# A change to a kernel

A Trainium2 kernel in Tile. Each change is traced through the code before it is run; then its result is given, and at the end why.

## The inputs

From the reference program:

~~~python
D_MODEL = 1024
BATCH = 1
SEQ = 256
DEPTH = 1
N_HEADS = 8
QK_NOPE_DIM = 64
QK_ROPE_DIM = 32
V_HEAD_DIM = 64
Q_LORA_RANK = 384
KV_LORA_RANK = 256
ROPE_BASE = 10000.0
Q_BLOCK = 128
QK_DIM = QK_NOPE_DIM + QK_ROPE_DIM
ATTN_WIDTH = N_HEADS * V_HEAD_DIM
CONV_CHANNELS = 512
CONV_KERNEL = 31
N_GROUPS = 4
EXPERTS_PER_GROUP = 8
TOP_K_IN_GROUP = 2
D_EXPERT = 128
EPS = 1e-6
SPLIT_POINTS = tuple(int(v) for v in np.cumsum([Q_LORA_RANK, KV_LORA_RANK, QK_ROPE_DIM, 2 * CONV_CHANNELS]))
IN_COLS = Q_LORA_RANK + KV_LORA_RANK + QK_ROPE_DIM + 2 * CONV_CHANNELS + 2 * D_MODEL
DEPTH_2 = 2
CHUNK = 64
N_MIXERS = 2
GDN_QK_HEADS = 8
GDN_V_HEADS = 16
GDN_HEAD_DIM = 128
GDN_QK_WIDTH = GDN_QK_HEADS * GDN_HEAD_DIM
GDN_V_WIDTH = GDN_V_HEADS * GDN_HEAD_DIM
GDN_CONV_CH = 2 * GDN_QK_WIDTH + GDN_V_WIDTH
GDN_IN_WIDTH = GDN_CONV_CH + GDN_V_WIDTH + 2 * GDN_V_HEADS
CONV_WIDTH = 4
FOX_HEADS = 16
FOX_HEAD_DIM = 64
FOX_WIDTH = FOX_HEADS * FOX_HEAD_DIM
def setup_inputs(seed=0):
    out = dict(first_inputs(seed))
    for name, value in second_inputs(seed + 1).items():
        if name != "x":
            out[name + "_2"] = value
    return out
def setup_inputs(seed=0):
    import zlib
    import numpy as np
    out = dict(_drawn_inputs(seed))
    spreads = {}
    factors = {'ada_b': 3.096,
     'norm1_g': 8.0,
     'norm2_g': 5.966,
     'q_norm_g': 8.0,
     'kv_norm_g': 8.0,
     'conv_b': 8.0,
     'conv_ln_g': 8.0,
     'conv_ln_b': 8.0,
     'router_group_b': 8.0,
     'router_expert_b': 8.0,
     'final_norm_g': 2.706,
     'ada_b_2': 3.192,
     'a_norm_w_2': 3.118,
     'b_qn_w_2': 8.0,
     'b_kn_w_2': 8.0,
     'b_f_bias_2': 27.64}
    for name, (base, spread) in spreads.items():
        noise = np.random.default_rng([zlib.crc32(name.encode()), seed]).standard_normal(out[name].shape)
        drawn = base * np.exp(spread * noise) if base else spread * noise
        out[name] = __import__('jax').numpy.asarray(drawn.astype(out[name].dtype))
    for name, factor in factors.items():
        out[name] = (out[name] * factor).astype(out[name].dtype)
    return out
~~~

## The kernel

This version passes the check below. Parts that the changes do not touch are left out, as marked.

~~~python
import math
from contextlib import ExitStack
import numpy as np
import concourse.bacc as bacc
import concourse.bass as bass
import concourse.tile as tile
from concourse import mybir
from concourse.bass_utils import run_bass_kernel_spmd
F = mybir.dt.float32
R = mybir.dt.float32r
B16 = mybir.dt.bfloat16
I32 = mybir.dt.int32
AF = mybir.ActivationFunctionType
OP = mybir.AluOpType
AX = mybir.AxisListType
PSUM = bass.MemoryType.PSUM
ET = mybir.EngineType
MANUAL = {ET.PE, ET.DVE, ET.Activation, ET.SP, ET.Pool}
S, D = 256, 1024
EPS = 1e-6
NEG = -1e30
def bcast(ap2d, parts):
    return bass.AP(tensor=ap2d.tensor, offset=ap2d.offset, ap=[[0, parts]] + [list(p) for p in ap2d.ap])
class Job:
    def __init__(self, load, body):
        self.load, self.body = load, body
        self.todo = self.gen = None
class Feed:
    def __init__(self):
        self.q, self.late, self.sides, self.hook = [], [], [], None
        self.ahead, self.due = 3, 0.0
    def add(self, *jobs):
        self.q += jobs
        self.prime()
    def later(self, fn, us=0.0):
        self.late.append([us, fn])
    def side(self, gen, rate):
        self.sides.append([gen, rate, 0.0])
    def active(self, gen):
        return any(s[0] is gen for s in self.sides)
    def exhaust(self, gen):
        for _ in gen:
            pass
        self.sides = [s for s in self.sides if s[0] is not gen]
    def prepare(self):
        for step in self.q[0].todo or ():
            step()
        self.q[0].todo = []
    def drain(self):
        while self.late:
            self.late.pop(0)[1]()
    def prime(self):
        for j in self.q[:self.ahead]:
            if j.todo is None:
                j.todo = j.load()
    def _step(self):
        j = self.q[0]
        while j.todo:
            j.todo.pop(0)()
        if j.gen is None:
            j.gen = j.body()
        try:
            c = next(j.gen)
        except StopIteration:
            self.q.pop(0)
            self.prime()
            return 0.0
        if len(self.q) > 1 and self.q[1].todo:
            self.q[1].todo.pop(0)()
        for e in self.late:
            e[0] -= c
        while any(e[0] <= 0 for e in self.late):
# ... lines 73 to 81 stand in the diff
        if self.hook:
            self.hook(c)
        return c
    def run(self, us):
        self.due += us
        while self.due > 0 and self.q:
            self.due -= self._step()
        self.due = min(self.due, 0.0)
    def finish(self, j=None):
        while self.q and (j is None or j in self.q):
            self._step()
        if not self.q:
            self.drain()
            for s in list(self.sides):
                self.exhaust(s[0])
class Kern:
    def __init__(self, tc, ctx, inp, out, taps=None):
        self.tc, self.nc, self.ctx, self.inp, self.out, self.taps = tc, tc.nc, ctx, inp, out, taps
        self.const = ctx.enter_context(tc.tile_pool(name="const", bufs=1))
        self.wp = ctx.enter_context(tc.tile_pool(name="weights", bufs=1))
        self.sm = ctx.enter_context(tc.tile_pool(name="small", bufs=2))
        self.res = ctx.enter_context(tc.tile_pool(name="resid", bufs=1))
        self.ps = ctx.enter_context(tc.tile_pool(name="psum", bufs=1, space=PSUM))
        self.NR, self.NH = 4, 4
        self.feed = Feed()
    def tap(self, name, ap, rearr=None):
        if self.taps is None or name not in self.taps:
            return
        shape = list(ap.shape)
        o = self.nc.dram_tensor("tap_" + name, shape, F, kind="ExternalOutput").ap()
        if ap.dtype != F:
            ap = ap.bitcast(F)
        self.nc.gpsimd.dma_start(o, ap)
    def pmm(self):
        return self.ps.tile([128, 512], F, name="mm", bufs=3)
    def ptp(self):
        return self.ps.tile([128, 512], F, name="tp", bufs=5)
    def constants(self):
        nc, c = self.nc, self.const
        jp = c.tile([128, 128], F, name="jp")
        nc.gpsimd.iota(jp, pattern=[[1, 128]], base=0, channel_multiplier=-1,
                       allow_small_or_imprecise_dtypes=True)
        self.ident = c.tile([128, 128], F, name="ident")
        nc.vector.tensor_scalar(self.ident, jp, 0.0, None, op0=OP.is_equal)
        self.identb = c.tile([128, 128], B16, name="identb")
        nc.vector.tensor_scalar(self.identb, jp, 0.0, None, op0=OP.is_equal)
        self.trile = c.tile([128, 128], F, name="trile")
        nc.vector.tensor_scalar(self.trile, jp, 0.0, None, op0=OP.is_ge)
        self.tribf = c.tile([128, 128], B16, name="tribf")
        nc.vector.tensor_scalar(self.tribf, jp, 0.0, None, op0=OP.is_gt)
        self.neglow = c.tile([128, 128], F, name="neglow")
        nc.vector.tensor_scalar(self.neglow, jp, 0.0, NEG, op0=OP.is_lt, op1=OP.mult)
        self.causb = c.tile([128, 128], B16, name="causb")
        nc.vector.tensor_scalar(self.causb, jp, 0.0, NEG, op0=OP.is_gt, op1=OP.mult)
        self.onesb = c.tile([128, 128], B16, name="onesb")
        nc.vector.memset(self.onesb, 1.0)
        self.ones = c.tile([128, 128], F, name="ones")
        nc.vector.memset(self.ones, 1.0)
        self.pexp = c.tile([128, 1], F, name="pexp")
        nc.vector.memset(self.pexp, -0.5)
        pid = c.tile([128, 1], I32, name="pid")
        nc.gpsimd.iota(pid, pattern=[[0, 1]], base=0, channel_multiplier=1)
        p32 = c.tile([128, 1], I32, name="p32")
        nc.vector.tensor_scalar(p32, pid, 31, None, op0=OP.bitwise_and)
# ... lines 146 to 183 left out
    def wpieces(self, w2d, ka, kb, n0, n):
# ... lines 185 to 188 left out
        for k0 in range(ka, kb, kper):
# ... lines 190 to 192 left out
            pieces.append(pc)
# ... lines 194 to 204 left out
        def step(i):
# ... lines 206 to 211 left out
        return pieces, [step(i) for i in range(len(units) + 1)]
# ... lines 213 to 317 left out
    def ada_load(self, w2d, ci, early=False, tiles=None):
        wv = w2d.rearrange("(p j) n -> p j n", j=8)
        out = []
        for hf in range(2):
# ... lines 322 to 329 left out
            out.append(v)
# ... lines 331 to 403 left out
    def rstd_parts(self, ss, n):
        t = self.sm.tile([128, 2], F, name="ssq")
        self.nc.vector.reduce_sum(t, ss, axis=AX.X)
# ... lines 407 to 472 left out
    def softmax_pt(self, sc, kts, scale, pool):
# ... lines 474 to 478 left out
        for t in range(n):
            nc.vector.reduce_max(mx[:, t:t + 1], sc[t], axis=AX.X)
# ... lines 481 to 493 left out
    def rope_tables(self, keep, tmp):
# ... lines 495 to 533 left out
        for _ in range(4):
            q = 2.0 ** (math.floor(math.log2(rem)) - 11)
            piece = math.floor(rem / q) * q
            pieces.append(piece)
# ... lines 538 to 540 left out
        for nm, off, cst in (("sin", 0.0, 0.0), ("cos", 0.25, math.pi / 2)):
# ... lines 542 to 556 left out
            outs.append(o)
# ... lines 558 to 574 left out
    def block1a(self):
        nc, tc, inp = self.nc, self.tc, self.inp
        const = self.const
        with tc.tile_pool(name="p1", bufs=1) as pool:
            def U(name, tag, *shape, dt=F):
                return pool.tile([128] + list(shape), dt, name=name, tag=tag, bufs=1)
            aw = inp["ada_w"][0]
            with tc.manual_schedule(engines={ET.PE, ET.Activation, ET.SP}):
                crep = self.cond_column(inp["c"], "crep1")
                braw = self.vec_load([inp["ada_b"][0].rearrange("(r c) -> r c", c=128),
# ... lines 585 to 591 left out
                h = (U("h_hi", "H0", 8, 256, dt=R), U("h_lo", "H1", 8, 256, dt=R))
                pa = [self.ada_part(crep, aw, 0, early=True)]
                xn = self.normed(x, pool, "xn", 1024, tag="XQ", bufs=1)
                for hf in range(2):
# ... lines 596 to 598 left out
                    pa.append(self.ada_part(crep, aw, 2 + hf, early=True))
# ... lines 600 to 629 left out
            with tc.manual_schedule(engines={ET.PE}):
                self.block1_rest(pool, U, x, h, crep, ql, kvl, vraw, craw)
        return x
    def block1_rest(self, pool, U, x, h, crep, ql, kvl, vraw, craw):
        nc, inp, const, feed = self.nc, self.inp, self.const, self.feed
# ... lines 635 to 655 left out
        def ukv(i):
            def ev(p):
                pv = p.rearrange("p t (h e) -> p t h e", h=2)
                for t in range(2):
                    nc.scalar.activation(k[:, t, 2 * i:2 * i + 2, 0:64], pv[:, t, :, 0:64], AF.Copy)
                    nc.vector.tensor_copy(v[:, t, 2 * i:2 * i + 2, :], pv[:, t, :, 64:128])
# ... lines 662 to 667 left out
        feed.finish(gq)
# ... lines 669 to 677 left out
        feed.finish(gk)
        kn = self.normed(kvl[:, :, 0:256], pool, "kn", 256, tag="T3", bufs=1)
        self.rope_tables(pool, U("ropetmp", "G1", 8, 256))
        feed.finish(gb0)
        qT += self.to_feat(qn, 3, pool, "qT", qg, tags=("T1", "T2"))[:2]
        feed.finish(ga0)
# ... lines 684 to 712 left out
        def hook(us):
            due[0] += us * self.CONV_RATE
            while due[0] >= 1:
                due[0] -= 1
                next(conv, None)
        feed.hook = hook
        q = U("q", "XQ", 2, 768)
        feed.finish(guq[2])
# ... lines 721 to 725 left out
        v = U("v", "T0", 2, 8, 64)
# ... lines 727 to 732 left out
        gates = [U(f"gates{i}", f"G{i}", 8, 256) for i in range(2)]
# ... lines 734 to 736 left out
        for n, c0 in (("b2s", 3072), ("sc2s", 4096)):
            bst[n] = const.tile([128, 8], F, name="bias_" + n)
            nc.scalar.dma_start(bst[n], inp["ada_b"][0, c0:c0 + 1024].rearrange("(p j) -> p j", j=8))
# ... lines 740 to 751 left out
        feed.finish(ga1)
# ... lines 753 to 755 left out
        ah = U("ah", "T1", 4, 256, dt=R)
        al = U("al", "T2", 4, 256, dt=R)
# ... lines 758 to 796 left out
        yh = U("yh", "H0", 8, 256, dt=R)
        yl = U("yl", "H1", 8, 256, dt=R)
        uh = U("u_hi", "T4", 4, 256, dt=R)
        ul = U("u_lo", "T5", 4, 256, dt=R)
# ... lines 801 to 815 left out
        gt1 = U("gt1r", "T0", 1024)
# ... lines 817 to 829 left out
        feed.hook = None
# ... lines 831 to 837 left out
        sq = U("csq", "T3", 4, 256)
# ... lines 839 to 841 left out
        feed.run(3.6)
# ... lines 843 to 850 left out
        feed.run(3.6)
# ... lines 852 to 857 left out
        feed.finish(last)
# ... lines 859 to 867 left out
        feed.finish()
        self.tap("x1", x)
    def staged(self, n, stages, us):
        m = len(stages)
        for r in range(n + m - 1):
            for j in range(m):
                if 0 <= r - j < n:
                    stages[j](r - j)
                    self.feed.run(us)
# ... lines 877 to 891 left out
    def ffn2(self, pool, nt, hid, dn):
# ... lines 893 to 899 left out
        for n in range(2):
# ... lines 901 to 911 left out
            out.append((yh, yl))
# ... lines 913 to 958 left out
    def dyn_index(self, pool, j, tag):
# ... lines 960 to 966 left out
        nc.vector.reduce_sum(r[:, 0:1], ind, axis=AX.X)
        nc.vector.reduce_sum(r[:, 1:2], i2, axis=AX.X)
# ... lines 969 to 973 left out
    def dyn_load(self, idxs, tile):
# ... lines 975 to 978 left out
        gv = inp["expert_w_gate"].rearrange("l g e (p j) f -> (l g e p) (j f)", j=8)
        uv = inp["expert_w_up"].rearrange("l g e (p j) f -> (l g e p) (j f)", j=8)
        dv = inp["expert_w_down"].rearrange("l g e f d -> (l g e f) d")
        for j, idx in enumerate(idxs):
            for dst, src in ((gu[j][:, 0, :], gv), (gu[j][:, 1, :], uv), (dd[:, j, :], dv)):
# ... lines 984 to 997 left out
    def moe(self, x):
        nc, tc, inp, feed = self.nc, self.tc, self.inp, self.feed
        with tc.tile_pool(name="p2", bufs=1, reuse_waits="tile") as pool:
            def T(name, *shape, dt=F):
                return pool.tile([128] + list(shape), dt, name=name)
# ... lines 1003 to 1049 left out
            with tc.manual_schedule(engines={ET.PE}):
                feed.add(*self.ada_gt2)
                feed.finish()
# ... lines 1053 to 1077 left out
                feed.finish(ada[0])
                def first_max(src, m, n, name):
# ... lines 1080 to 1084 left out
                    nc.vector.reduce_max(mr, eq, axis=AX.X)
# ... lines 1086 to 1090 left out
                nc.vector.reduce_max(gm, gl, axis=AX.X)
# ... lines 1092 to 1099 left out
                for t in range(2):
                    nc.vector.tensor_tensor(lm[:, t], ev4[:, t], ohg[:, t, :, None].to_broadcast([128, 4, 8]),
                                            OP.mult)
                    nc.vector.reduce_sum(es_[:, t], lm[:, t].rearrange("p g e -> p e g"), axis=AX.X)
                m1 = T("m1", 2)
                nc.vector.reduce_max(m1, es_, axis=AX.X)
# ... lines 1106 to 1109 left out
                nc.vector.reduce_max(mx2, e2, axis=AX.X)
# ... lines 1111 to 1122 left out
                nc.vector.reduce_sum(gs, ge, axis=AX.X)
# ... lines 1124 to 1164 left out
                for i in range(2):
# ... lines 1166 to 1168 left out
                    nc.vector.reduce_sum(s_, pr_, axis=AX.X)
                    slots.append(s_)
# ... lines 1171 to 1173 left out
                feed.finish()
# ... lines 1175 to 1231 left out
    def join(self, U, acc, x, mid=None):
        nc = self.nc
        gf = U("gfin", "M0", 1024)
        self.row(self.gfin, gf)
        ss = self.sm.tile([128, 2, 2, 2], F, name="jss", bufs=1)
        xg = U("xg", "P0", 2, 1024)
        junk = U("jjunk", "M1", 2, 1024, dt=B16)
# ... lines 1239 to 1262 left out
        xn = self.scaled(xg, r2, U("xn", "P1", 2, 1024))
# ... lines 1264 to 1284 left out
        for d in (15, 13, 11, 9, 7, 5, 3):
            nc.vector.scalar_tensor_tensor(t[2], t[2], 1.0 / d, t[1], op0=OP.add, op1=OP.mult)
            yield
        nc.vector.scalar_tensor_tensor(t[2], t[2], 1.0, t[0], op0=OP.add, op1=OP.mult)
        yield
        nc.vector.scalar_tensor_tensor(t[3], t[2], 2.0, t[3], op0=OP.mult, op1=OP.add)
        yield
    def ada2(self, i, j, tiles=None):
        return self.ada_g(self.crep2, self.inp["ada_w_2"][i], 12 + 6 * i, j, self.m2[i][j // 2], j % 2,
                          tiles=tiles)
    def mod_scale(self, i):
        sh, sc, _ = self.m2[i]
        self.nc.vector.scalar_tensor_tensor(sc, sc, 1.0, self.nw2[i], op0=OP.add, op1=OP.mult)
        return sc, sh
    def out_proj(self, h, ko, w2d, gate, x, post=None):
        nc = self.nc
        def make(i):
            sl = slice(256 * i, 256 * i + 256)
            def ev(t, p):
                y = self.sm.tile([128, 512], F, name="yg", tag="hft", bufs=2)[:, 0:256]
                nc.vector.tensor_mul(y, p, gate[0][:, sl])
                nc.vector.tensor_add(x[:, t, sl], x[:, t, sl], y)
                nc.scalar.activation(y, x[:, t, sl], AF.Square, accum_out=self.ssq4[:, t, i:i + 1])
                if post:
                    post(i, t, sl)
            return self.gemm_wide(h, ko, w2d, 256 * i, ev)
        return [j for i in range(4) for j in make(i)]
    def block2_setup(self):
        inp = self.inp
        self.crep2 = self.cond_column(inp["c_2"], "crep2")
        self.m2 = [[self.const.tile([128, 8], F, name=f"mod2{i}{j}") for j in range(3)] for i in range(2)]
        nc, c = self.nc, self.const
        def load(name, *shape):
            return c.tile([128] + list(shape), F, name=name)
        self.alog, self.dtb, self.fb = load("alog", 16), load("dtb", 16), load("fb", 16)
        nc.scalar.dma_start(self.alog, bcast(inp["a_A_log_2"][0], 128))
        nc.scalar.dma_start(self.dtb, bcast(inp["a_dt_bias_2"][0], 128))
        nc.scalar.dma_start(self.fb, bcast(inp["b_f_bias_2"][0], 128))
        self.qw, kw = load("qw", 1), load("kw", 1)
        nc.gpsimd.memset(self.qw, 1.0)
        nc.scalar.dma_start(self.qw[0:64], inp["b_qn_w_2"].rearrange("o d -> d o"))
        nc.scalar.dma_start(kw[0:64], inp["b_kn_w_2"].rearrange("o d -> d o"))
        nc.vector.tensor_scalar(self.qw[0:64], self.qw[0:64], kw[0:64], 0.125, op0=OP.mult, op1=OP.mult)
        self.wba, self.wf = load("wba", 8, 32), load("wf", 8, 16)
        nc.scalar.dma_start(self.wba, inp["a_w_in_2"][0, :, 6144:6176].rearrange("(k p) n -> p k n", p=128))
        nc.scalar.dma_start(self.wf, inp["b_w_in_2"][0, :, 4096:4112].rearrange("(k p) n -> p k n", p=128))
        self.aconv = self.vec_columns([inp["a_conv_w_2"][0].rearrange("t (b c) -> (t b) c", c=128)], "aconv")
    def layer_a(self, acc, x):
        tc = self.tc
        with tc.tile_pool(name="p3", bufs=1, reuse_waits="tile") as pool, \
                tc.tile_pool(name="p3d", bufs=1, space=bass.MemoryType.DRAM) as dram, \
                tc.manual_schedule(engines=MANUAL):
            self.lo_pool = True
            self.gdn(pool, dram, acc, x)
    def gdn(self, pool, dram, acc, x):
        nc, inp, feed, ident = self.nc, self.inp, self.feed, self.ident
        def U(name, tag, *shape, dt=F):
            return pool.tile([128] + list(shape), dt, name=name, tag=tag, bufs=1)
        def T(name, *shape):
            return pool.tile([128] + list(shape), F, name=name)
        def A(j, *tags):
            return self.ada2(0, j, [U(f"ada{t}", t, 2048) for t in tags])
        win = inp["a_w_in_2"][0]
        kq = []
# ... lines 1349 to 1356 stand in the diff
                return self.aconv[:, tap * 32 + blk + b:tap * 32 + blk + b + 1]
            for b in range(2):
                nc.scalar.activation(acc[:, b, :], p[:, b, :], AF.Copy, scale=w(b, 3))
            for sh in (1, 2, 3):
                for b in range(2):
                    nc.vector.scalar_tensor_tensor(acc[:, b, sh:], p[:, b, 0:256 - sh], w(b, 3 - sh),
                                                   acc[:, b, sh:], op0=OP.mult, op1=OP.add)
            def silu():
                for c, d in enumerate(dst):
                    nc.scalar.activation(d, acc[:, :, c * 128:(c + 1) * 128], AF.Silu)
                if then:
                    feed.later(then, 1.2)
            feed.later(silu, 2.4)
        def transposed(src):
            p = self.ptp().rearrange("p (h d) -> p h d", h=4)
            for i, ap in enumerate(src):
                nc.tensor.transpose(p[:, i, :], ap, ident)
            return p
        def qk_g(a, i, then=None):
            def ev(bp, p):
                conv(p, 8 * a + 2 * i, [kq[c][:, 1 - a, 2 * i:2 * i + 2, :] for c in range(2)], then)
            return self.gemm_feat_g(h, 8, win, 1024 * a + 256 * i, 256, ev)
        def v_g(i):
            vt = []
            def turn():
# ... lines 1382 to 1389 stand in the diff
            return self.gemm_feat_g(h, 8, win, 2048 + 256 * i, 256, ev)
        def z_g(i):
            def ev(p):
                nc.scalar.activation(zb[0][:, (i // 2) % 2, :, 256 * (i % 2):256 * (i % 2) + 256], p, AF.Silu)
            return self.gemm_tok_g(h, 8, win, 4096 + 256 * i, 256, ev)
        def norms(a, pn):
            nc.vector.tensor_scalar(ssq[:, a], pn, 1.0, EPS, op0=OP.mult, op1=OP.add)
            yield
            yield from self.rsqrt_g(rn[:, a], ssq[:, a], T(f"rnt{a}", 16))
            nc.vector.tensor_scalar(rx[:, a].rearrange("p c (h r) -> p (c h) r", r=2),
                                    rn[:, a, :, None].to_broadcast([128, 16, 2]),
                                    1.0 if a else 128.0 ** -0.5, None, op0=OP.mult)
            yield
        def squares(a, i, pn, sq):
            for c in range(2):
                nc.scalar.activation(sq[:, c], kq[c][:, 1 - a, 2 * i:2 * i + 2, :], AF.Square)
            def sums():
                for c in range(2):
                    for j in range(2):
                        n = 8 * c + 2 * i + j
                        nc.tensor.matmul(pn[:, n:n + 1], sq[:, c, j, :], self.ones[:, 0:1], start=True, stop=True)
            feed.later(sums, 1.0)
        h = (U("h3_hi", "H0", 8, 256, dt=R), U("h3_lo", "H1", 8, 256, dt=R))
        hf = U("h3_f", "P2", 8, 256)
        pns = [None, None]
        def then(a, i):
            def fn():
                if i == 0:
                    pns[a] = self.ptp()[:, :16]
                squares(a, i, pns[a], pool.tile([128, 2, 2, 128], F, name="vt", bufs=2))
            return fn
        gk, gq = [[qk_g(a, i, then(a, i)) for i in range(4)] for a in (1, 0)]
        gv, gz = [v_g(i) for i in range(8)], [z_g(i) for i in range(8)]
        ada_b = [self.ada2(1, j) for j in range(6)]
        feed.ahead = 4
        feed.add(A(4, "A0", "A1"), A(5, "X0", "X1"), *gk)
        nc.scalar.activation(self.alog, self.alog, AF.Exp)
        trigt = T("trigt", 128)
        nc.vector.tensor_scalar(trigt, self.neglow, 1.0 / NEG, None, op0=OP.mult)
        def mid():
            if len(feed.q) > 4:
                feed.finish(feed.q[0])
            else:
                feed.prepare()
        xn = self.join(U, acc, x, mid)
        self.feat(xn, 0, 8, h[0], h[1], hf, *self.mod_scale(0))
        kq += [U(f"kq{c}", f"P{c}", 2, 8, 128) for c in range(2)]
        feed.finish(gk[0])
        pba = self.ptp()
        for t in range(2):
            for k in range(8):
                nc.tensor.matmul(pba[:, 32 * t:32 * t + 32], hf[:, k, t * 128:(t + 1) * 128], self.wba[:, k, :],
                                 start=k == 0, stop=k == 7)
        ba, beta, xa, g = T("ba", 2, 32), T("beta", 2, 16), T("xa", 32), T("g", 2, 16)
        sp = [T(f"sp{i}", 32) for i in range(4)]
        def strengths():
            nc.vector.tensor_copy(ba, pba[:, 0:64].rearrange("p (t n) -> p t n", t=2))
            nc.vector.tensor_add(xa.rearrange("p (t n) -> p t n", t=2), ba[:, :, 16:32],
                                 self.dtb[:, None, :].to_broadcast([128, 2, 16]))
            nc.scalar.activation(beta, ba[:, :, 0:16], AF.Exp, scale=-1.0)
            yield
            yield from self.softplus_g(xa, sp)
            nc.vector.scalar_tensor_tensor(g, sp[3].rearrange("p (t n) -> p t n", t=2), -1.0,
# ... lines 1453 to 1461 left out
        feed.finish(gk[1])
# ... lines 1463 to 1473 left out
        feed.add(gq[0], ada_b[0], gq[1], gq[2], ada_b[1], gq[3])
        feed.run(1.2)
        Mt = [U(f"Mt{g_}", f"M{g_}", 2, 8, 128) for g_ in range(2)]
        At = [U(f"At{g_}", f"A{g_}", 2, 8, 128) for g_ in range(2)]
        for g_ in range(2):
            for c in range(2):
                for q4 in range(2):
                    h0 = 8 * g_ + 4 * q4
                    pr = transposed([G[:, c, h0 + j:h0 + j + 1].to_broadcast([128, 128]) for j in range(4)])
                    E = At[g_][:, c, 4 * q4:4 * q4 + 4, :]
                    nc.vector.tensor_tensor(E, pr, G[:, c, h0:h0 + 4, None].to_broadcast([128, 4, 128]),
                                            OP.subtract)
                    nc.gpsimd.tensor_tensor(E, E, self.neglow[:, None, :].to_broadcast([128, 4, 128]), OP.add)
                    feed.run(0.9)
        def decays():
            for g_ in range(2):
                nc.scalar.activation(At[g_], At[g_], AF.Exp)
        feed.later(decays, 1.2)
        feed.finish(gk[3])
        def products(g_, c, b):
            p = self.ptp().rearrange("p (h t) -> p h t", h=4)
            for j in range(4):
                nc.tensor.matmul(p[:, j, :], kq[c][:, 0, 4 * g_ + j, :], kq[c][:, b, 4 * g_ + j, :],
                                 start=True, stop=True)
            E = At[g_][:, c].rearrange("p (h r) t -> p h r t", r=2)
            out = E if b else Mt[g_][:, c].rearrange("p (h r) t -> p h r t", r=2)
            nc.vector.tensor_tensor(out, E, p[:, :, None, :].to_broadcast([128, 4, 2, 128]), OP.mult)
        d1 = dram.tile([32, 4, 32, 32], F, name="d1")
        d2 = dram.tile([32, 4, 32, 32], F, name="d2")
        d3 = dram.tile([32, 128], F, name="d3")
        nbg, nbpe = T("nbg", 2, 2, 8), T("nbpe", 16)
        ktok = U("ktok", "KT", 8, 128)
        NU = U("NU", "P2", 2, 32, 32)
        N_, U_ = NU[:, 0], NU[:, 1]
        Uflat = U_.rearrange("p j i -> p (j i)")
        nc.gpsimd.memset(Uflat, 0.0)
        nc.gpsimd.memset(Uflat[:, 0:1024:33], 1.0)
        bT, bl = U("bT", "X1", 128), T("bl", 32)
        feed.run(3.6)
        for g_ in range(2):
            for c in range(2):
                products(g_, c, 0)
                feed.run(0.9)
            for b in range(4):
                sl = slice(32 * b, 32 * b + 32)
                nc.sync.dma_start(d1[16 * g_:16 * g_ + 16, b].rearrange("h j i -> j h i"),
                                  Mt[g_][sl, :, :, sl].rearrange("j c h i -> j (c h) i"))
        feed.drain()
        nc.sync.dma_start(N_, d1.rearrange("h b j i -> (h b) j i"))
        def strengths2():
            yield from norms(1, pns[1])
            nc.vector.tensor_mul(brk, beta, rx[:, 1])
            yield
            nc.vector.scalar_tensor_tensor(nbp, brk, -1.0, rx[:, 1], op0=OP.mult, op1=OP.mult)
            yield
            for g_ in range(2):
                nc.vector.tensor_copy(nbg[:, g_], nbp[:, :, 8 * g_:8 * g_ + 8])
            nc.vector.tensor_mul(nbpe, nbp[:, 1], eG[:, 1])
        side = strengths2()
        feed.side(side, 5.0)
        feed.run(3.6)
        feed.exhaust(side)
        pb = self.ptp()
        nc.tensor.transpose(pb[:32, 0:128], nbg.rearrange("p g c h -> p (g c h)"), ident)
        nc.vector.tensor_copy(bT[:32], pb[:32, 0:128])
        nc.sync.dma_start(d3, bT[:32])
        nc.sync.dma_start(bl, d3.rearrange("h (b i) -> (h b) i", b=4))
        for q4 in range(2):
# ... lines 1542 to 1548 stand in the diff
            tmpb = U("tmpb", "X1", 256)
            for j in range(31):
                tmp = tmpb[:, 0:(j + 1) * (31 - j)].rearrange("p (a b) -> p a b", a=j + 1)
                nc.vector.tensor_tensor(tmp, U_[:, 0:j + 1, j:j + 1].to_broadcast([128, j + 1, 31 - j]),
                                        N_[:, j:j + 1, j + 1:].to_broadcast([128, j + 1, 31 - j]), OP.mult)
                yield
                nc.vector.tensor_add(U_[:, 0:j + 1, j + 1:], U_[:, 0:j + 1, j + 1:], tmp)
                yield
        side = inverse()
        feed.run(self.NU_WAIT)
        feed.side(side, self.NU_RATE)
        feed.finish(gq[3])
        feed.run(5.0)
        rx2 = T("rx2", 2, 16)
        def qnorms():
            yield from norms(0, pns[0])
            nc.vector.scalar_tensor_tensor(rx2, rx[:, 0], 1.0 / 128, rx[:, 0], op0=OP.mult, op1=OP.mult)
        for g_ in range(2):
            for c in range(2):
                products(g_, c, 1)
# ... lines 1569 to 1575 stand in the diff
        nc.sync.dma_start(d2.rearrange("h b j i -> (h b) j i"), U_)
        Mi = [m.rearrange("p c h t -> p (c h) t") for m in Mt]
        nbi = [nbg[:, g_].rearrange("p c h -> p (c h)") for g_ in range(2)]
        pairs = ((slice(0, 32), slice(32, 64)), (slice(64, 96), slice(96, 128)))
        lo64, hi64 = slice(0, 64), slice(64, 128)
        parts = []
        for g_ in range(2):
            nc.gpsimd.memset(Uf[g_], 0.0)
            Ud = XT[g_][:, 0:512].rearrange("p (h i) -> p h i", h=16)
            Td = XT[g_][:, 512:1024].rearrange("p (h i) -> p h i", h=16)
            TX = XT[g_][:, 1024:2048].rearrange("p (h i) -> p h i", h=16)
            parts.append((Ud, Td, TX))
            nc.gpsimd.memset(TX[0:32, :, 32:64], 0.0)
            for b in range(4):
                sl = slice(32 * b, 32 * b + 32)
                nc.sync.dma_start(Ud[sl], d2[16 * g_:16 * g_ + 16, b].rearrange("h j i -> j h i"))
        feed.run(self.XT_WAIT)
        def place(g_):
            Ud, Td, TX = parts[g_]
            nc.vector.transpose(XT[g_][:, 512:1024], XT[g_][:, 0:512])
            for b in range(4):
                sl = slice(32 * b, 32 * b + 32)
                nc.scalar.activation(Uf[g_][sl, :, sl], Ud[sl], AF.Copy)
            nc.vector.tensor_copy(TX[0:32, :, 0:32], Td[0:32])
            nc.vector.tensor_copy(TX[32:64, :, 32:64], Td[32:64])
        def x1(g_):
            Xs, Td, TX = parts[g_]
            p = self.ptp().rearrange("p (h i) -> p h i", h=16)
            for hd in range(16):
                for l, u in pairs:
                    nc.tensor.matmul(p[u, hd, :], Mi[g_][l, hd, u], Td[l, hd, :], start=True, stop=True)
            for l, u in pairs:
                nc.vector.tensor_tensor(Xs[u], p[u], nbi[g_][u, :, None].to_broadcast([32, 16, 32]), OP.mult)
        def u1(g_):
            Xs, Td, TX = parts[g_]
            p = self.ptp().rearrange("p (h i) -> p h i", h=16)
            for hd in range(16):
                for l, u in pairs:
                    nc.tensor.matmul(p[l, hd, :], Xs[u, hd, :], Uf[g_][u, hd, u], start=True, stop=True)
                nc.tensor.matmul(p[32:64, hd, :], Uf[g_][32:64, hd, 32:64], Xs[32:64, hd, :],
                                 start=True, stop=True)
            for l, u in pairs:
                nc.scalar.activation(Uf[g_][l, :, u], p[l], AF.Copy)
            nc.vector.tensor_copy(TX[32:64, :, 0:32], p[32:64])
        def x2(g_):
            Xs, Td, TX = parts[g_]
            for hs in (slice(0, 8), slice(8, 16)):
                p = self.ptp().rearrange("p (h i) -> p h i", h=8)
                for j in range(8):
                    hd = hs.start + j
                    nc.tensor.matmul(p[hi64, j, :], Mi[g_][lo64, hd, hi64], TX[lo64, hd, :],
                                     start=True, stop=True)
                nc.vector.tensor_tensor(TX[hi64, hs, :], p[hi64],
                                        nbi[g_][hi64, hs, None].to_broadcast([64, 8, 64]), OP.mult)
        def u2(g_):
            Xs, Td, TX = parts[g_]
            for hs in (slice(0, 8), slice(8, 16)):
                p = self.ptp().rearrange("p (h i) -> p h i", h=8)
                for j in range(8):
                    hd = hs.start + j
                    nc.tensor.matmul(p[lo64, j, :], TX[hi64, hd, :], Uf[g_][hi64, hd, hi64],
                                     start=True, stop=True)
                nc.scalar.activation(Uf[g_][lo64, hs, hi64], p[lo64], AF.Copy)
        for f in (place, x1, u1, x2, u2):
# ... lines 1640 to 1648 stand in the diff
        W1, R2 = W0, Wd
        oh, ol = [], []
        gate = []
        out = self.out_proj((Tiles(oh), Tiles(ol)), 16, inp["a_w_out_2"][0], gate, x)
        def gated(hg):
            hs = slice(4 * hg, 4 * hg + 4)
            r = self.sm.tile([128, 2, 4], F, name="ossq")
            def norm(c, o):
                sq = self.sm.tile([128, 4, 128], F, name="osq", tag="hft", bufs=2)
                nc.scalar.activation(sq, o, AF.Square)
                def fn():
                    nc.vector.reduce_sum(r[:, c], sq, axis=AX.X)
                    nc.gpsimd.tensor_tensor(r[:, c], r[:, c], rx2[:, c, hs], OP.mult)
                    nc.gpsimd.tensor_scalar(r[:, c], r[:, c], EPS, None, op0=OP.add)
                    nc.gpsimd.tensor_tensor(r[:, c], r[:, c], self.pexp.to_broadcast([128, 4]), OP.pow)
                    nc.gpsimd.tensor_tensor(r[:, c], r[:, c], rx[:, 0, c, hs], OP.mult)
                feed.later(fn, 1.0)
            def scale(c, o):
                for j in range(4):
                    zv = zb[0][:, hg % 2, c, 128 * j:128 * j + 128]
                    nc.vector.scalar_tensor_tensor(zv, o[:, j, :], r[:, c, j:j + 1], zv, op0=OP.mult, op1=OP.mult)
            ohl = U(f"o{hg}", ("M0", "M1", "A0", "P0")[hg], 2, 4, 256, dt=R)
            oh.append(ohl[:, 0])
            ol.append(ohl[:, 1])
            zv = zb[0][:, hg % 2].rearrange("p t (h d) -> p t h d", h=4)
            def turn(k0):
                p = self.ptp().rearrange("p (k t) -> p k t", k=2)
                for k in range(2):
                    for t in range(2):
                        nc.tensor.transpose(p[:, k, t * 128:(t + 1) * 128], zv[:, t, k0 + k, :], ident)
                sl = slice(k0, k0 + 2)
                nc.scalar.activation(ohl[:, 0, sl, :], p, AF.Copy, scale=self.anw)
# ... lines 1681 to 1691 stand in the diff
                p = self.ptp().rearrange("p (h d) -> p h d", h=4)
                for j in range(4):
                    l, r_ = fn(j)
                    nc.tensor.matmul(p[:, j, :], l, r_, start=True, stop=True)
                return p
            def two(fn):
                p = self.ptp().rearrange("p (h d) -> p h d", h=4)
                for j in range(2):
                    l, r_ = fn(j)
                    nc.tensor.matmul(p[:, 2 * j:2 * j + 2, :], l, r_, start=True, stop=True)
                return p
            pw = four(lambda j: (Uf[g_][:, 0, h0 + j, :], v[:, 0, j, :]))
            nc.vector.tensor_tensor(Wd, pw, bc(dk[:, 0]), OP.mult)
            nc.scalar.activation(W0, pw, AF.Copy)
            feed.run(step)
            norm, scale, turn = gated(hg)
            pS = two(lambda j: (ktok[:, 2 * hg + j, :], Wd[:, 2 * j:2 * j + 2, :]))
            nc.scalar.activation(St, pS, AF.Copy)
            po = four(lambda j: (At[g_][:, 0, h0 + j, :], W0[:, j, :]))
            nc.scalar.activation(o0, po, AF.Copy)
            norm(0, o0)
            feed.run(step)
            pk = two(lambda j: (kq[1][:, 0, 2 * hg + j, :], St[:, 2 * j:2 * j + 2, :]))
            nc.vector.tensor_tensor(R2, pk, bc(nbpe), OP.mult)
            nc.vector.tensor_add(R2, R2, v[:, 1])
            pq = two(lambda j: (kq[1][:, 1, 2 * hg + j, :], St[:, 2 * j:2 * j + 2, :]))
            nc.vector.tensor_tensor(o1, pq, bc(eG[:, 1]), OP.mult)
            feed.run(step)
            pw = four(lambda j: (Uf[g_][:, 1, h0 + j, :], R2[:, j, :]))
            nc.scalar.activation(W1, pw, AF.Copy)
            feed.run(step)
# ... lines 1723 to 1741 stand in the diff
        feed.drain()
        feed.finish()
        self.tap("xb0", x)
    MERGE_STEP, DELTA_STEP, NU_WAIT, NU_RATE, XT_WAIT = 0.8, 2.8, 5.0, 3.0, 5.0
    def layer_b(self, x):
        tc = self.tc
        with tc.tile_pool(name="p4", bufs=1, reuse_waits="tile") as pool, \
                tc.manual_schedule(engines=MANUAL):
            self.fox(pool, x)
    def fox(self, pool, x):
        nc, inp, feed, ident = self.nc, self.inp, self.feed, self.ident
        def T(name, *shape, dt=F):
            return pool.tile([128] + list(shape), dt, name=name)
        win = inp["b_w_in_2"][0]
        hi, lo, hf = [T("h4" + n, 8, 256, dt=dt) for n, dt in (("h", R), ("l", R), ("f", F))]
        h = (hi, lo)
        zT, v = T("zT", 8, 256), T("v", 2, 1024)
        qa, ka = T("qa", 2, 16, 66), T("ka", 2, 16, 66)
        qss = T("qss", 4, 2, 2, 4)
        oh, ol = T("oh4", 8, 256, dt=R), T("ol4", 8, 256, dt=R)
        gate, gout = T("gate_b", 1024), T("gout", 1024)
        def zg(i):
            def ev(bp, p):
                nc.scalar.activation(zT[:, 2 * i:2 * i + 2, :], p, AF.Silu)
            return self.gemm_feat_g(h, 8, win, 3072 + 256 * i, 256, ev)
        def qk(i, a):
            dst = (qa, ka)[a]
            def ev(p):
                pv = p.rearrange("p t (h d) -> p t h d", h=4)
                sq = self.sm.tile([128, 2, 256], F, name="hft", bufs=2)
                nc.scalar.activation(sq, p, AF.Square)
                nc.vector.tensor_copy(dst[:, :, 4 * i:4 * i + 4, 0:64], pv)
                nc.vector.reduce_sum(qss[:, i, a], sq.rearrange("p t (h d) -> p t h d", h=4), axis=AX.X)
                if a:
                    qr = self.rstd(qss[:, i].rearrange("p a t h -> p (a t h)"), 1.0 / 64, 16) \
                        .rearrange("p (a t h) -> p a t h", a=2, t=2)
                    for b, eng in ((0, nc.vector), (1, nc.gpsimd)):
                        d = (qa, ka)[b][:, :, 4 * i:4 * i + 4, 0:64]
                        eng.tensor_tensor(d, d, qr[:, b, :, :, None].to_broadcast([128, 2, 4, 64]), OP.mult)
            return self.gemm_tok_g(h, 8, win, 1024 * a + 256 * i, 256, ev)
        def vg(i):
            def ev(p):
                nc.scalar.activation(v[:, :, 256 * i:256 * i + 256], p, AF.Copy)
            return self.gemm_tok_g(h, 8, win, 2048 + 256 * i, 256, ev)
        xn = self.scaled(x, self.rstd_parts(self.ssq4, 1024), pool.tile([128, 2, 1024], F, name="xn4", tag="X", bufs=1))
        nc.gpsimd.memset(qa[:, :, :, 65:66], 1.0)
        nc.gpsimd.memset(ka[:, :, :, 64:65], 1.0)
        chunks = [[qk(i, 0), qk(i, 1), vg(i)] for i in range(4)]
        zs = [zg(i) for i in range(4)]
        feed.add(*chunks[0], *zs)
        for i in range(1, 4):
            feed.add(*chunks[i])
        a_, b_ = self.mod_scale(1)
        self.feat(xn, 0, 8, hi, lo, hf, a_, b_)
        pf = self.ptp()
        for t in range(2):
            for k in range(8):
                nc.tensor.matmul(pf[:, 16 * t:16 * t + 16], hf[:, k, t * 128:(t + 1) * 128], self.wf[:, k, :],
                                 start=k == 0, stop=k == 7)
        xf = T("xf", 32)
        nc.vector.tensor_add(xf.rearrange("p (t n) -> p t n", t=2),
                             pf[:, 0:32].rearrange("p (t n) -> p t n", t=2),
                             self.fb[:, None, :].to_broadcast([128, 2, 16]))
# ... lines 1805 to 1809 left out
        feed.finish(chunks[0][0])
# ... lines 1811 to 1819 left out
        feed.finish(zs[3])
        st = [{} for _ in range(16)]
        cur = [0]
        def turn(hd):
            if hd % 4 == 0:
                cur[0] = hd // 4
                feed.finish(chunks[cur[0]][2])
# ... lines 1827 to 1871 left out
        xg = pool.tile([128, 2, 1024], F, name="xg4", tag="X", bufs=1)
# ... lines 1873 to 1875 left out
        feed.finish()
# ... lines 1877 to 1889 left out
def build(tc, inp, out, taps=None, stop=None):
    with ExitStack() as ctx:
# ... lines 1892 to 1896 left out
        if stop == "1":
            with tc.tile_pool(name="pj", bufs=1) as pool:
                kern.join(lambda n, tag, *sh, dt=F: pool.tile([128] + list(sh), dt, name=n, tag=tag, bufs=1), acc, x)
# ... lines 1900 to 1918 left out
~~~

## The check

Each version is built for the chip and then run in the instruction-level simulator with its race detector on. The run must end, and the outputs must be finite and agree with the reference within bounds. A version can fail by a data race, a semaphore race, a deadlock, NaN or inf, wrong values, a read of memory that it has not written, or a refusal by the build. The simulator fills memory that was never written with NaN and refuses most reads of bytes that still belong to an earlier tile. Tile gives a tile its slot at its first write; tiles of one tag take their slots in the order in which the code first writes them, while other ready work may be reordered; a deadlock over slots is found when the kernel is built.

## Change 1, to the kernel above

~~~diff
--- before.py
+++ after.py
@@ -73,9 +73,10 @@
             e = next(e for e in self.late if e[0] <= 0)
             self.late.remove(e)
             e[1]()
-        for s in list(self.sides):
+        for s in self.sides:
             s[2] += c * s[1]
-            while s[2] >= 1 and s in self.sides:
+        while any(s[2] >= 1 for s in self.sides):
+            for s in [s for s in self.sides if s[2] >= 1]:
                 s[2] -= 1
                 if next(s[0], self) is self:
                     self.sides.remove(s)
@@ -1349,8 +1350,7 @@
         ssq, rn = T("ssqk", 2, 16), T("rn", 2, 16)
         rx = T("rx", 2, 2, 16)
         brk, nbp = T("brk", 2, 16), T("nbp", 2, 16)
-        vs = U("vs", "V", 2, 2, 4, 128)
-        zb = []
+        vs, zb, vdone = [], [], set()
         def conv(p, blk, dst, then=None):
             acc = pool.tile([128, 2, 256], F, name="cacc", bufs=2)
             def w(b, tap):
@@ -1382,8 +1382,9 @@
                 pv = transposed([vt[0][:, c, b, :] for c in range(2) for b in range(2)]) \
                     .rearrange("p (c h) d -> p c h d", c=2)
                 j = 2 * (i % 2)
-                nc.vector.tensor_tensor(vs[:, (i // 2) % 2, :, j:j + 2, :], pv,
+                nc.vector.tensor_tensor(vs[0][:, (i // 2) % 2, :, j:j + 2, :], pv,
                                         brk[:, :, 2 * i:2 * i + 2, None].to_broadcast([128, 2, 2, 128]), OP.mult)
+                vdone.add(i)
             def ev(bp, p):
                 vt.append(pool.tile([128, 2, 2, 128], F, name="vt", bufs=2))
                 conv(p, 16 + 2 * i, [vt[0][:, c] for c in range(2)], turn)
@@ -1542,7 +1543,8 @@
             feed.run(0.6)
             nc.scalar.activation(ktok[:, 4 * q4:4 * q4 + 4, :],
                                  transposed([kq[0][:, 0, 4 * q4 + j, :] for j in range(4)]), AF.Copy)
-        feed.add(gv[0], ada_b[2], gv[1], gv[2], ada_b[3], gv[3])
+        zb.append(U("zb", "X0", 2, 2, 512))
+        feed.add(gz[0], ada_b[2], gz[1], gz[2], ada_b[3], gz[3], ada_b[4])
         def inverse():
             nc.vector.tensor_tensor(N_, N_, bl[:, None, :].to_broadcast([128, 32, 32]), OP.mult)
             yield
@@ -1569,7 +1571,7 @@
                 feed.run(1.2)
         feed.side(qnorms(), 2.0)
         Uf = [U(f"Uf{g_}", ("P0", "P2")[g_], 16, 128) for g_ in range(2)]
-        XT = [U(f"XT{g_}", f"X{g_}", 2048) for g_ in range(2)]
+        XT = [U(f"XT{g_}", ("X1", "V")[g_], 2048) for g_ in range(2)]
         while feed.active(side) and feed.q:
             feed.run(0.1)
         feed.exhaust(side)
@@ -1640,9 +1642,8 @@
             for g_ in range(2):
                 f(g_)
                 feed.run(self.MERGE_STEP)
-        feed.finish()
         Uf = [u.rearrange("p (c h) t -> p c h t", c=2) for u in Uf]
-        zb.append(U("zb", "X0", 2, 2, 512))
+        vs.append(U("vs", "V", 2, 2, 4, 128))
         wk = U("wk", "X1", 4, 4, 128)
         W0, Wd, St, o1 = [wk[:, i] for i in range(4)]
         o0 = T("o0", 4, 128)
@@ -1681,11 +1682,10 @@
                 nc.vector.scalar_tensor_tensor(ohl[:, 1, sl, :], p, self.anw, ohl[:, 0, sl, :].bitcast(F),
                                                op0=OP.mult, op1=OP.subtract)
             return norm, scale, turn
-        def delta(hg):
+        def delta(hg, step):
             g_, h0 = hg // 2, 4 * (hg % 2)
             hs = slice(4 * hg, 4 * hg + 4)
-            v = vs[:, hg % 2]
-            step = self.DELTA_STEP
+            v = vs[0][:, hg % 2]
             def bc(col):
                 return col[:, hs, None].to_broadcast([128, 4, 128])
             def four(fn):
@@ -1723,19 +1723,18 @@
             po = four(lambda j: (At[g_][:, 1, h0 + j, :], W1[:, j, :]))
             nc.vector.tensor_add(o1, o1, po)
             norm(1, o1)
-            feed.finish(gz[2 * hg + 1])
             scale(0, o0)
             feed.later(lambda: scale(1, o1), 3.0)
             feed.later(lambda: turn(0), 4.5)
             feed.later(lambda: turn(2), 5.0)
-        feed.add(gz[0], gz[1], gv[4])
+        groups = ((gv[0], gv[1]), (gv[2], gv[3], ada_b[5]), (gz[4], gv[4], gv[5]), (gz[5], gv[6], gv[7], gz[6]),
+                  [gz[7]] + out)
+        feed.add(*groups[0])
         for hg in range(4):
-            feed.add(*((gv[5], gz[2], gz[3], gv[6]), (gv[7], gz[4], gz[5]), (gz[6], gz[7], ada_b[4]),
-                       ada_b[5:] + out)[hg])
-            if hg > 1:
-                feed.finish(gv[2 * hg + 1])
-            delta(hg)
-            feed.run(self.DELTA_STEP)
+            feed.add(*groups[hg + 1])
+            while 2 * hg + 1 not in vdone:
+                feed.run(0.1)
+            delta(hg, (2.8, 3.0, 3.4, 2.2)[hg])
         gate.append(U("gate_a", "KT", 1024))
         self.row(self.m2[0][2], gate[0])
         feed.finish(out[0])
~~~

### Trace

1. Hunks in order.
- `_step`: sides now advance one item each per round.
- `gdn` head: `vs` is no longer made early (tag V) and becomes a list; `vdone` is new.
- v `turn`: writes `vs[0]` and adds `i` to `vdone`.
- After `ktok`: `zb` is made in X0, and the queue gets gz[0..3], ada_b[2..4].
- `XT`: tags X0,X1 become X1,V.
- After the merge: `feed.finish()` goes and `vs` is made in V; `wk` stays in X1.
- `delta(hg, step)`: reads `vs[0]`.
- Tail: `feed.finish(gz[2 * hg + 1])` and `feed.run(self.DELTA_STEP)` go; new `groups`, a `vdone` wait, and steps 2.8, 3.0, 3.4, 2.2.

2. Sides. Each round takes a fresh list of sides with `s[2] >= 1`, subtracts 1 and steps each. An ended generator is removed from `self.sides`, so `any(...)` stops seeing it, and no entry is stepped twice in a round. The printed overlap is `inverse()` (N_, U_, tmpb) with `qnorms()` (ssq, rn, rx, rx2). They share no tile, so their interleaving cannot change values.

3. Sizes. zb is 2·2·512 = 2048 floats, vs is 2·2·4·128 = 2048, XT is 2048 and wk is 4·4·128 = 2048. Each takes 8 KiB per partition. V and X0 already held 8 KiB tiles, so space does not grow.

4. Tag X0: `A(5, "X0", "X1")`, then zb. The ada job stands ahead of gk in the queue, and `feed.finish(gk[0])` runs long before gz[0]. The first zb write is therefore emitted after the last read of the ada weights. XT[0] no longer lives there.

5. Tag X1: ada, bT, tmpb, XT[0], wk. `feed.exhaust(side)` emits all tmpb work before the first XT[0] write (memset of TX, DMA into Ud). wk is first written in `delta`, after u2(1). First writes follow the code's order.

6. Tag V: XT[1], then vs. Can a gv job write vs while XT[1] is live? The gv jobs enter the queue only from `feed.add(*groups[0])` on, after the merge loop. The slot wait points backwards, to readers already emitted, so no cycle forms.

7. What did the removed `feed.finish()` guarantee? It drained the queue, the late list and the sides. gz[0..3] remain ahead of gv[0] in the FIFO, so `1 in vdone` implies they are done. `qnorms` was completed by that call; now it advances at rate 2.0 during XT_WAIT (5), ten MERGE_STEPs (8 µs), gv[0] and gv[1]. The queued work supplies well over 20 steps before `norm`'s `fn` reads rx2 and rx. The length of `rsqrt_g` is left out, but it would have to be very long to matter. pns[0] is read in the first yield, so its PSUM slot frees early.

8. Can `while 2 * hg + 1 not in vdone` spin on an empty queue? v's turn comes 2.4 + 1.2 = 3.6 µs after its `ev`. Behind gv[1] stand gv[2], gv[3], ada_b[5]; behind gv[3], ada_b[5], gz[4], gv[4], gv[5]; behind gv[5], gz[5] and three more; behind gv[7], gz[6], gz[7] and out. Work always remains.

9. vs halves. gv[4], gv[5] write half 0 and are added after delta(0) has emitted all reads of `v`. gv[6], gv[7] write half 1 and are added after delta(1). gv[2], gv[3] write half 1 during or after delta(0), which reads half 0. Every overwrite is emitted after the reads, and Tile orders it.

10. zb overwrite. gz[4] writes half 0, which `turn(2)` of hg 0 reads 5.0 µs of feed cost after delta(0). Can its `ev` come first? The job's cost lies in omitted lines. By arithmetic, with three hi/lo products (assumed), it is 2·8·3 = 48 matmuls of 256 columns, near 107 ns each, about 5.1 µs. gz[4] is added only after delta(0) has registered its turns, and ada_b[5] may precede it. At worst it starts from zero and its eviction falls near 5.1, after 5.0. The margin is thin on that estimate, wider if ada_b[5] is unfinished. gz[5] stands after gv[4], gv[5], hence far later. gz[6] (half 1) stands after gz[5], gv[6], gv[7], well beyond hg 1's turns.

11. zb readiness without the removed finish. hg 0 and 1: gz[0..3] precede gv[1]. hg 2: gz[4] precedes gv[5]; gz[5] is next, with 3.6 µs spent in the wait and 4·3.4 = 13.6 in delta, against 5.1 needed. hg 3: gz[6] gets 3.6 in the wait, so 1.5 + 5.1 = 6.6 µs remain until gz[7] ends, against 4·2.2 = 8.8 before `scale(0, o0)`. It closes for job costs below about 6.2.

12. o1 in wk: `scale(1, o1)` is due 3.0 µs after delta; the next delta rewrites o1 only after three steps at its smallest 2.2, or at least two before St and o1 are neared. For hg 3 the wait on vdone adds more. r has bufs=2, and hg+1 uses the other slot.

13. out against the last turns. out[0] may have run about 8.8 − 6.6 = 2.2 µs when delta(3) ends. If the sixteen k chunks ran in plain order at 6·107 ns, they would reach k=12 at 7.7 µs, thus 5.5 after delta(3), past the turns at 4.5 and 5.0. The gemm order is left out; the smaller last step 2.2 keeps out from running further ahead.

14. ohl tags: M0, M1 are free after the merge. A0 (At[0]) and P0 (Uf[0]) are last read in delta(1) and first rewritten by the turns of hg 2 and 3. No new operand form or engine appears; the z eviction stays a ScalarE activation from PSUM.

15. Weighing. Slots, halves and the wait loop close on printed lines. The riskiest access is gz[4]'s write to zb half 0 before hg 0's turns; `feed.add(*groups[hg + 1])` placed after delta(0), with ada_b[5] ahead of it, is what closes it, subject to unseen costs. Steps 11 and 13 have similar margins. A miss would give wrong values or an unwritten read. The forecast is a pass.

Verdict before the run: it passes the check (chance of passing: 76 in 100).

### Result

The version passed the check.

## Why change 1 passed

A near version read memory that it had not written, or went out of bounds:

~~~text
RuntimeError: Attempt to read data for sbuf tensor vs_7144 (id: 931) accessed memory that's potentially conflicting with
  - XT1_6663 (line 1343, 
~~~

From that version to this one:

~~~diff
--- before.py
+++ after.py
@@ -1351,5 +1351,5 @@
         rx = T("rx", 2, 2, 16)
         brk, nbp = T("brk", 2, 16), T("nbp", 2, 16)
-        vs, zb = [], []
+        vs, zb, vdone = [], [], set()
         def conv(p, blk, dst, then=None):
             acc = pool.tile([128, 2, 256], F, name="cacc", bufs=2)
@@ -1385,4 +1385,5 @@
                 nc.vector.tensor_tensor(vs[0][:, (i // 2) % 2, :, j:j + 2, :], pv,
                                         brk[:, :, 2 * i:2 * i + 2, None].to_broadcast([128, 2, 2, 128]), OP.mult)
+                vdone.add(i)
             def ev(bp, p):
                 vt.append(pool.tile([128, 2, 2, 128], F, name="vt", bufs=2))
@@ -1727,14 +1728,12 @@
             feed.later(lambda: turn(0), 4.5)
             feed.later(lambda: turn(2), 5.0)
-        feed.add(gv[0], gv[1])
-        feed.finish(gv[1])
-        feed.run(3.6)
+        groups = ((gv[0], gv[1]), (gv[2], gv[3], ada_b[5]), (gz[4], gv[4], gv[5]), (gz[5], gv[6], gv[7], gz[6]),
+                  [gz[7]] + out)
+        feed.add(*groups[0])
         for hg in range(4):
-            feed.add(*((gv[2], gv[3], ada_b[5]), (gz[4], gv[4], gv[5]), (gz[5], gv[6], gv[7], gz[6]),
-                       [gz[7]] + out)[hg])
+            feed.add(*groups[hg + 1])
+            while 2 * hg + 1 not in vdone:
+                feed.run(0.1)
             delta(hg, (2.8, 3.0, 3.4, 2.2)[hg])
-            if hg < 3:
-                feed.finish(gv[2 * hg + 3])
-                feed.run(3.6)
         gate.append(U("gate_a", "KT", 1024))
         self.row(self.m2[0][2], gate[0])
~~~

The easiest place to break is `delta` reading `v = vs[0][:, hg % 2]`. `vs` now reuses tag V after XT[1], and a half is filled only by the `turn` callbacks, which run behind `feed.later(silu, 2.4)` and then `feed.later(then, 1.2)`. A job leaving the queue therefore does not mean its `turn` was emitted.

This version tests the write itself: `vdone.add(i)` follows the `vs[0]` write, and `while 2 * hg + 1 not in vdone` holds back `delta`. The queue is first-in first-out and every `turn` has the same delay, so the odd index covers the even one. Each next group is added before the wait, so work remains to advance the clock.

The near version used `feed.finish(gv[2 * hg + 3])` and `feed.run(3.6)`. Code rules make that unreliable: callbacks fire only on whole `_step` costs, `due` carries earlier overshoot, and `run` stops when the queue empties, without draining. Its first `feed.finish(gv[1])` did empty the queue and drain. Half 1 before `delta(1)`, with only `ada_b[5]` left queued, is thus the likely read. The message fits: `vs_7144` was read where `XT1_6663` still owned bytes. Later halves would hold old `vs` values instead (not run).

On a chip. No chip run of this version is shown, and a pass in the simulator leaves that open.

The trace in hindsight. The forecast was right, but the ranking missed the main risk. Step 8 holds the deciding wait, yet tests only whether it ends; step 7 uses `1 in vdone` only for the gz jobs. Step 15 names gz[4]'s write to `zb` as riskiest, while the near run failed on `vs`.

Step 12 is false in "only after three steps": `o1` is rewritten after two `feed.run(step)` calls, nominally 4.4 at 2.2 each and less any overshoot carried in `due`, still above 3.0. Its "at least two before St" is false too: `St` is rewritten after one call, which is harmless because `scale(1, o1)` does not read it.

Steps 10, 11 and 13 rest on guessed job costs (5.1, and 107 ns per matmul) and left-out gemm lines; step 7 rests on the unseen length of `rsqrt_g`. The pass settles that these orders held in this build, not how wide the margins are.

To carry over. When a full queue drain is replaced by partial waits and a buffer moves onto a reused tag, check that the wait tests the deferred callback that writes the buffer, not the end of its job plus a nominal delay.
